# A change to a kernel

A Trainium2 kernel in raw Bass. Each change is traced through the code before it is run; then its result is given, and at the end why.

## The inputs

From the reference program:

~~~python
D_MODEL = 1024
BATCH = 1
SEQ = 1024
DEPTH = 1
CHUNK = 64
Q_BLOCK = 128
HEAD_DIM = 64
N_HEADS_FOX = 8
N_HEADS_DSA = 8
IDX_HEADS = 8
IDX_DIM = 64
TOPK_MAX = 256
ROPE_THETA = 10000.0
N_GROUPS = 4
EXPERTS_PER_GROUP = 8
N_EXPERTS = N_GROUPS * EXPERTS_PER_GROUP
TOP_K_INNER = 2
D_EXPERT = 512
EPS = 1e-6
W_FOX = N_HEADS_FOX * HEAD_DIM
W_DSA = N_HEADS_DSA * HEAD_DIM
IN_SPLITS = (W_FOX, W_FOX, W_FOX, N_HEADS_FOX,
             W_DSA, HEAD_DIM, HEAD_DIM,
             IDX_HEADS * IDX_DIM, IDX_DIM, IDX_HEADS,
             D_MODEL, D_MODEL)
IN_COLS = 3 * W_FOX + N_HEADS_FOX + W_DSA + 2 * HEAD_DIM + IDX_HEADS * IDX_DIM + IDX_DIM + IDX_HEADS + 2 * D_MODEL
POOL_WINDOWS = (2, 4, 8, 16)
POOL_GROUPS = len(POOL_WINDOWS)
POOL_WIDTH = D_MODEL // 2
POOL_GROUP_DIM = POOL_WIDTH // POOL_GROUPS
RNN_WIDTH = D_MODEL
RNN_HEADS = 16
RNN_HEAD_DIM = RNN_WIDTH // RNN_HEADS
RNN_CONV = 4
LRU_C = 8.0
D_FF = 3 * D_MODEL
FFN_CONV = 3
PLE_DIM = 256
N_BRANCH = 2
def setup_inputs(seed=0):
    out = dict(first_inputs(seed))
    for name, value in second_inputs(seed + 1).items():
        if name != "x":
            out[name + "_2"] = value
    return out
def setup_inputs(seed=0):
    import zlib
    import numpy as np
    out = dict(_drawn_inputs(seed))
    spreads = {}
    factors = {'norm1_g': 4.293,
     'b_gate': 8.0,
     'qn_fox': 8.0,
     'kn_fox': 8.0,
     'qn_dsa': 8.0,
     'kn_dsa': 8.0,
     'router_b_grp': 33.189,
     'router_b_exp': 30.842,
     'b_rg_gates_2': 21.748,
     'ffn_conv_b_2': 5.176,
     'g_ple_gate_2': 8.0,
     'g_ple_post_2': 3.818,
     'norm2_g': 3.838,
     'g_mix_pre_2': 2.877,
     'g_mix_post_2': 3.319,
     'pool_scale_2': 3.786,
     'g_ffn_post_2': 3.512}
    for name, (base, spread) in spreads.items():
        noise = np.random.default_rng([zlib.crc32(name.encode()), seed]).standard_normal(out[name].shape)
        drawn = base * np.exp(spread * noise) if base else spread * noise
        out[name] = __import__('jax').numpy.asarray(drawn.astype(out[name].dtype))
    for name, factor in factors.items():
        out[name] = (out[name] * factor).astype(out[name].dtype)
    return out
~~~

## The kernel

This version passes the check below. Parts that the changes do not touch are left out, as marked.

~~~python
from contextlib import ExitStack
import numpy as np
import concourse.bass as bass
from concourse import mybir
F32 = mybir.dt.float32
F32R = mybir.dt.float32r
BF16 = mybir.dt.bfloat16
I32 = mybir.dt.int32
ACT = mybir.ActivationFunctionType
ALU = mybir.AluOpType
AX = mybir.AxisListType
ds = bass.ds
P = 128
D = 1024
T = 1024
KD = D // P
NB = T // P
HALF = 512
# ... lines 19 to 25 left out
FE = 512
# ... lines 27 to 54 left out
VECTORS = [
    [("ada_b", 48), ("norm1_g", 8), ("norm2_g", 8), ("b_gate", 16), ("c", 8), ("g_mix_pre_2", 8),
     ("g_mix_post_2", 8), ("g_ffn_pre_2", 8), ("g_ffn_post_2", 8), ("qn_fox", 1), ("kn_fox", 1),
     ("qn_dsa", 1), ("kn_dsa", 1), ("freq", 2)],
    [("g_ple_gate_2", 8), ("g_ple_post_2", 8), ("conv_w_2", 32), ("conv_b_2", 8), ("b_rg_gates_2", 16),
     ("lru_lambda_2", 8), ("ffn_conv_b_2", 24), ("pool_scale_2", 4)],
    [("ffn_conv_w_2", 72)],
]
VROWS = [sum(n for _, n in t) for t in VECTORS]
VCOL = {}
for _t, _tile in enumerate(VECTORS):
    _at = _t * P
    for _name, _n in _tile:
        VCOL[_name] = _at
        _at += _n
C_FQ, C_FK, C_FV, C_FL, C_DQ, C_DK, C_DV, C_IQ, C_IK, C_IW, C_G = (
# ... lines 71 to 77 stand in the diff
    N0[_name] = _at
    _at += _n
N_VEC = sum(2 if n == 1 else 1 for t in VECTORS for _, n in t) + 1
def flat(ap):
    names = [f"a{i}" for i in range(len(ap.shape))]
    return ap.rearrange(f"{' '.join(names)} -> ({' '.join(names)})")
def program(nc, A, out):
    alloc = nc.alloc_sbuf_tensor_at
    sems, suffix = {}, ""
    def S(name):
        if name not in sems:
            sems[name] = nc.alloc_semaphore(name=name + suffix)
        return sems[name]
# ... lines 91 to 102 left out
    wraw = alloc("wraw", [P, 2, KD, P], F32, offset=o_raw)
    whi = alloc("whi", [P, 2, KD, P], F32R, offset=o_whi)
    wlo = alloc("wlo", [P, 2, KD, P], F32R, offset=o_wlo)
    Ah = alloc("Ah", [P, KD, T], F32R, offset=o_ah)
    Al = alloc("Al", [P, KD, T], F32R, offset=o_al)
    Bh = alloc("Bh", [P, KD, T], F32R, offset=o_bh)
    Bl = alloc("Bl", [P, KD, T], F32R, offset=o_bl)
    C = alloc("C", [P, KD, T], F32, offset=o_c)
    TT = alloc("TT", [P, 4, T], F32, offset=o_t)
# ... lines 112 to 132 left out
    def vec(name, j=0, n=1):
        return VEC[:, VCOL[name] + j:VCOL[name] + j + n]
    def vecd(name, j):
        return VEC[:, ds(j + VCOL[name], 1)]
# ... lines 137 to 166 left out
    R = lambda name, shape, off, dt=F32: alloc(name, shape, dt, offset=o_bh + 4096 + off)
# ... lines 168 to 211 left out
    RG = alloc("RG", [P, KD, T], F32, offset=o_bh)
# ... lines 213 to 221 left out
    pTh = alloc("pTh", [P, 2, T], F32R, offset=o_ah + 16384)
    pTl = alloc("pTl", [P, 2, T], F32R, offset=o_ah + 24576)
    X3 = alloc("X3", [P, KD, T], F32, offset=o_al)
    PL = RG
    assert at <= 229344, at
    acc = [nc.alloc_psum_tensor(f"acc{i}", [P, T], F32) for i in range(2)]
    XX = nc.alloc_psum_tensor("XX", [P, T], F32)
    X = [XX[:, i * HALF:(i + 1) * HALF] for i in range(2)]
    Y = nc.alloc_psum_tensor("Y", [P, T], F32)
# ... lines 231 to 242 left out
    w_land = [S("w_land0"), S("w_land1")]
    w_lo, w_used = S("w_lo"), S("w_used")
    acc_free = [S("acc_free0"), S("acc_free1")]
# ... lines 246 to 257 left out
    WPP = A["w_ple_proj_2"][0].rearrange("(k p) n -> p k n", p=P)
    landed = {}
    count = [0, 0]
    for name, n in ITEMS:
        for j in range(n):
            i = N0[name] + j
            count[i % 2] += 16 * {"keys": 2, "dviwfl": 3}.get(name, 1)
            landed[i] = count[i % 2]
# ... lines 266 to 274 left out
    def take(r):
        taken[r] += 1
        return taken[r] - 1 or None
    def product_run(pe, n0, n, ih, il, k=KD, k0=0):
        with pe.Fori(0, n // 2) as i:
            for r in range(2):
                product(pe, n0 + 2 * i + r, r, ih, il, k, k0, free=i + taken[r])
        taken[0] += n // 2
        taken[1] += n // 2
    def load(sp, n, r, src, k=KD, m=P, first=False, part=0):
        if not first:
            sp.wait_ge(w_lo, n - 1)
        sp.dma_start(wraw[:, r, 0:k, part:part + m], src).then_inc(w_land[r], 16)
    def load_run(sp, n0, n, src_of, k=KD):
        with sp.Fori(0, n // 2) as i:
            for r in range(2):
                load(sp, n0 + 2 * i + r, r, src_of(2 * i + r), k)
    def split(pool, n, r, land, k=KD, m=P, first=False):
        ch = chain(pool, "pool")
        pool.wait_ge(w_land[r], land)
        if not first:
            pool.wait_ge(w_used, n - 1)
        ch(pool.tensor_tensor(whi[:, r, 0:k, 0:m], wraw[:, r, 0:k, 0:m], one[:, 0:1].unsqueeze(2).broadcast_to([P, k, m]),
                              ALU.mult))
        pool.tensor_tensor(wlo[:, r, 0:k, 0:m], wraw[:, r, 0:k, 0:m], whi[:, r, 0:k, 0:m].bitcast(F32),
                           ALU.subtract).then_inc(w_lo, 1)
    def split_run(pool, n0, n, k=KD):
        ch = chain(pool, "pool")
        with pool.Fori(0, n // 2) as i:
            ch.enter(i, 2)
            for r in range(2):
                split(pool, n0 + 2 * i + r, r, i * 16 + landed[n0 + r], k)
            ch.leave(n // 2)
    def product(pe, n, r, ih, il, k=KD, k0=0, m=P, free=None, ready=None, after=None, ahead=None):
        pe.wait_ge(w_lo, n + 1)
        if free is not None:
            pe.wait_ge(acc_free[r], free)
        for j in range(k):
            if ahead is not None:
                ahead(j)
            if ready is not None:
                pe.wait_ge(ready[0], ready[1] + j + 1)
            for h in range(2):
                o = acc[r][0:m, h * HALF:(h + 1) * HALF]
                cols = slice(h * HALF, (h + 1) * HALF)
                pe.matmul(o, whi[:, r, j, 0:m], ih[:, k0 + j, cols], start=(j == 0), stop=False)
                pe.matmul(o, whi[:, r, j, 0:m], il[:, k0 + j, cols], start=False, stop=False)
                last = pe.matmul(o, wlo[:, r, j, 0:m], ih[:, k0 + j, cols], start=False, stop=(j == k - 1))
            if after is not None and j < k - 1:
                after(j)
        last.then_inc(w_used, 1)
        if after is not None:
            after(k - 1)
# ... lines 328 to 335 left out
    def ada_columns(pe, total, cols, n):
        pe.wait_ge(S("ada_sum"), n)
        for m in range(KD):
            last = pe.matmul(cols[:, m:m + 1], total[:, m * P:(m + 1) * P], one[:], start=True, stop=True)
# ... lines 340 to 342 left out
        ch = chain(pool, "pool")
# ... lines 344 to 351 left out
        ch(pool.affine_select(out=causb[:], in_=causb[:], compare_op=ALU.is_ge, fill=NEG, base=0,
                              pattern=[[-1, P]], channel_multiplier=1))
        ch(pool.affine_select(out=strict[:], in_=strict[:], compare_op=ALU.is_gt, fill=0.0, base=0,
                              pattern=[[1, P]], channel_multiplier=-1))
        pool.sem_inc(S("setup"), 1)
    @block.sync
    def _(sp):
# ... lines 359 to 379 left out
        sp.dma_start(tiles(x0T), C[:]).then_inc(S("x0T_st"), 16)
    @block.tensor
    def _(pe):
# ... lines 383 to 388 left out
        for m in range(KD):
            free = take(m % 2)
            if free is not None:
                pe.wait_ge(acc_free[m % 2], free)
            for b in range(NB):
                last = pe.transpose(acc[m % 2][:, b * P:(b + 1) * P], xrows[:, b, m * P:(m + 1) * P], ident[:])
            last.then_inc(S("xT_ps"), 1)
    @block.scalar
    def _(act):
        ch = chain(act, "act")
        act.wait_ge(S("setup"), 3)
        ch(act.activation(cact[:, 0, :], vec("c", 0, 8), ACT.Sigmoid))
        act.sem_inc(S("setup"), 1)
        for m in range(KD):
            act.wait_ge(S("xT_ps"), m + 1)
            ch(act.activation(C[:, m, :], acc[m % 2][:], ACT.Copy))
            act.sem_inc(acc_free[m % 2], 1)
            act.sem_inc(S("xT_done"), 1)
    @block.vector
    def _(dve):
        ch = chain(dve, "dve")
# ... lines 410 to 414 left out
        ch(dve.tensor_tensor(cact[:, 1, :], cact[:, 0, :], vec("c", 0, 8), ALU.mult))
# ... lines 416 to 421 left out
        ch(dve.tensor_tensor(MOD[:, 0:16], X[1][:, 0:16], vec("ada_b", 0, 16), ALU.add))
        ch(dve.scalar_tensor_tensor(gm[:, 0, :], MOD[:, 8:16], 1.0, vec("norm1_g", 0, 8), ALU.add, ALU.mult))
    LN_EXP = "natural_log_exp_and_others"
    def mean_square(tag, src, tmp, wait, summed=0, on_pe=False):
# ... lines 426 to 437 left out
        def _(pe):
            if not on_pe:
                pe.wait_ge(S(tag + "_sum"), KD)
            for m in range(KD if on_pe else 1):
                if on_pe:
                    pe.wait_ge(S(tag + "_sq"), m + 1)
                add_mean(pe, tmp[:, m % 2 if on_pe else 2, :], m == 0, m == KD - 1 or not on_pe,
                         tag + ("_sum" if on_pe else "_mean"))
        @block.vector
        def _(dve):
# ... lines 448 to 455 left out
            newton_step(dve, ch, tag, tmp[:, 2, :], tmp[:, 3, :])
    def add_mean(pe, squares, first, last, done):
        for h in range(2):
            ins = pe.matmul(Y[:, h * HALF:(h + 1) * HALF], meanD[:], squares[:, h * HALF:(h + 1) * HALF],
                            start=first, stop=last)
        ins.then_inc(S(done), 1)
    def root(act, tag, r, mean_done):
        ch = chain(act, "act")
        act.wait_ge(S(mean_done[0]), mean_done[1])
# ... lines 465 to 475 stand in the diff
        if dve is not None:
            dve.wait_ge(S(tag + "_hi"), m + 1)
            dve.scalar_tensor_tensor(Al[:, m, :], C[:, m, :], gain(m), Ah[:, m, :].bitcast(F32), ALU.mult, ALU.subtract)\
               .then_inc(S(tag + "_lo"), 1)
    def normed(tag, src, rstd, gain, shift, dh, dl, wait, keep=False):
        @block.vector
        def _(dve):
            ch = chain(dve, "dve")
# ... lines 484 to 486 left out
            def low(m):
                dve.wait_ge(S(tag + "_hi"), m + 1)
                if shift is None or keep:
# ... lines 490 to 502 left out
        def _(act):
            for m in range(KD):
# ... lines 505 to 507 left out
                if shift is None or keep:
# ... lines 509 to 513 left out
    mean_square("n1", C, N1T, lambda act, m: act.wait_ge(S("xT_done"), m + 1) if m else act.wait_ge(S("xT_ps"), 8),
# ... lines 515 to 521 left out
    normed("n1", C, N1T[:, 2, :], lambda m: gm[:, 0, m:m + 1], lambda m: MOD[:, m:m + 1], Ah, Al, n1_wait)
# ... lines 523 to 533 left out
    row = lambda t, j: t[:, ds(j, 1), :].rearrange("p a n -> p (a n)")
    half = lambda h: slice(HD * (h % 2), HD * (h % 2) + HD)
    G0, V0, Q0 = N0["gates"], N0["fv"], N0["qkd"]
    Q_TILES = (8, 9, 10, 11, 0, 4, 1, 5, 2, 6, 3, 7)
    two_banks = (Y, XX)
    index_units = [(j, b, e) for j in range(4) for b in range(2, NB) for e in range(2)]
    dot_pairs = [(j, b, c, min(HALF, SCW[b] - c)) for j in range(4) for b in range(2, NB) for c in range(0, SCW[b], HALF)]
# ... lines 541 to 578 left out
    def _(pool):
        for n in range(Q0 + 12):
            split(pool, n, n % 2, landed[n], m=HD + 16 if n == 5 else P, first=n < 2)
    @block.tensor
    def _(pe):
# ... lines 584 to 587 left out
        def mean_of(src, bank, done):
            for h in range(2):
                last = pe.matmul(bank[:, h * HALF:(h + 1) * HALF], meanH[:], src[:, h * HALF:(h + 1) * HALF],
                                 start=True, stop=True)
            last.then_inc(S(done), 1)
        def dots(g):
# ... lines 594 to 600 left out
            for e in range(2):
                last = pe.matmul(two_banks[g % 2][:, e * HALF:e * HALF + w], IQ[half(e), j, b * P:(b + 1) * P],
# ... lines 603 to 643 left out
        for n in range(Q0 + 12):
            product(pe, n, n % 2, Ah, Al, free=take(n % 2), ready=(S("n1_lo"), 0) if n == 0 else None,
                    m=HD + 16 if n == 5 else P, after=lambda k, n=n: between(n, k))
            if n == 5:
                pe.wait_ge(S("k_norm"), 1)
                mean_of(SQ[:, 0, :], XX, "k_norm")
        q_mean(11)
    @block.scalar
    def _(act):
        ch = chain(act, "act")
        def out_of(n, *parts):
            act.wait_ge(w_used, n + 1)
            for dst, src, func, kw in parts:
                ch(act.activation(dst, src, func, **kw))
            act.sem_inc(acc_free[n % 2], 1)
# ... lines 659 to 664 left out
        for j in range(4):
            out_of(j, copy(IQ[:, j, :], acc[j % 2][:]))
# ... lines 667 to 669 left out
        out_of(4, copy(IK[0:HD, :], acc[0][0:HD, :]), copy(KX[HD:P, :], acc[0][HD:P, :]))
# ... lines 671 to 679 left out
        out_of(5, copy(E[0:HD + 16, 5, :], acc[1][0:HD + 16, :]))
# ... lines 681 to 708 left out
        def gate(j):
            act.wait_ge(w_used, G0 + j + 1)
# ... lines 711 to 713 left out
            act.sem_inc(acc_free[j % 2], 1)
# ... lines 715 to 776 left out
        ch = chain(dve, "dve")
# ... lines 778 to 799 left out
        z, e, l, t, fz, before = (FZ[:, k, :, :] for k in (0, 1, 2, 3, 4, 5))
# ... lines 801 to 901 left out
    def _(sp):
        sp.wait_ge(S("nF_st"), 16)
        sp.wait_ge(w_used, N0["qkd"] + 12)
# ... lines 905 to 919 left out
    def _(pe):
        def scores(u):
            kind, j, b = units[u]
            for e in range(2):
                pe.wait_ge(acc_free[e], take(e))
# ... lines 925 to 978 left out
    def _(dve):
        ch = chain(dve, "dve")
        def biased(s):
# ... lines 982 to 991 left out
            dve.sem_inc(acc_free[s % 2], 1)
            dve.sem_inc(S("s_max"), 1)
        def scaled(s):
            dve.wait_ge(S("exps"), s + 1)
            ch(dve.reciprocal(rinv(s), psum(s)))
            w = SCW[units[s // 2][2]]
            dve.tensor_scalar(Pb[s % 6][:, 0:w], Pb[s % 6][:, 0:w], rinv(s), None, ALU.mult).then_inc(S("p_ready"), 1)
# ... lines 999 to 1023 left out
    def _(act):
        ch = chain(act, "act")
# ... lines 1026 to 1038 left out
        def out_of_bank(u):
            kind, j, b = units[u]
            act.wait_ge(S("pv"), u + 1)
            cols = slice((b - 3) * P, (b + 1) * P)
            dst = OF if kind == "fox" else OD
            act.activation(dst[:, j, cols], Y[:, cols], ACT.Copy).then_inc(S("o_out"), 1)
# ... lines 1045 to 1057 left out
        for j in range(8):
            src = OF if j < 4 else OD
            act.activation(Ah[:, j, :], src[:, j % 4, :], ACT.Copy).then_inc(S("o_hi"), 1)
    @block.vector
    def _(dve):
        ch = chain(dve, "dve")
# ... lines 1064 to 1069 left out
    def _(sp):
# ... lines 1071 to 1074 left out
        def gate_pair(m, r):
            for g in range(2):
                sp.dma_start(TT[:, 2 * r + g, :], gates1[ds(m * P + g * D, P), :]).then_inc(S(f"gate_in{r}"), 16)
# ... lines 1078 to 1087 left out
        sp.dma_start(C[:], tiles(x0T)).then_inc(S("x0T_in"), 16)
# ... lines 1089 to 1106 left out
    def _(dve):
        ch = chain(dve, "dve")
        with dve.Fori(0, 4) as i:
            ch.enter(i, 8)
            for r in range(2):
                m = 2 * i + r
                dve.wait_ge(S(f"gate_in{r}"), i * 32 + 32)
                for g in range(2):
                    dve.wait_ge(w_used, 2 * m + N0["proj"] + g + 1)
                    ch(dve.tensor_tensor(TT[:, 2 * r + g, :], TT[:, 2 * r + g, :], acc[g][:], ALU.mult))
                    dve.sem_inc(acc_free[g], 1)
# ... lines 1118 to 1124 left out
        for m in range(KD):
            dve.wait_ge(w_used, N0["wout"] + m + 1)
            ch(dve.scalar_tensor_tensor(C[:, m, :], acc[m % 2][:], MOD[:, 16 + m:17 + m], C[:, m, :],
                                        ALU.mult, ALU.add))
            dve.sem_inc(acc_free[m % 2], 1)
# ... lines 1130 to 1132 left out
        ch = chain(act, "act")
# ... lines 1134 to 1139 left out
    def _(sp):
        for m in range(KD):
            sp.wait_ge(S("x1_done"), m + 1)
            sp.dma_start(x1T[m * P:(m + 1) * P, :], C[:, m, :]).then_inc(S("x1T_st"), 16)
        sp.wait_ge(w_used, N0["wout"] + 8)
# ... lines 1145 to 1157 left out
        ch = chain(dve, "dve")
# ... lines 1159 to 1164 left out
    LOGITS = N_GRP + N_EXP
# ... lines 1166 to 1185 left out
    def _(pe):
        pe.wait_ge(S("rt_split"), 1)
        for j in range(KD):
            pe.wait_ge(S("n2_lo"), j + 1)
            for h in range(2):
                o, cols = Y[0:LOGITS, h * HALF:(h + 1) * HALF], slice(h * HALF, (h + 1) * HALF)
# ... lines 1192 to 1200 left out
        for b in range(NB):
            pe.wait_ge(acc_free[b % 2], take(b % 2))
# ... lines 1203 to 1216 left out
    def _(act):
        ch = chain(act, "act")
# ... lines 1219 to 1221 left out
        for b in range(NB):
            act.wait_ge(S("h2_turned"), b + 1)
            ch(act.activation(hrow[:, b, :], acc[b % 2][:], ACT.Copy))
            act.sem_inc(acc_free[b % 2], 1)
# ... lines 1226 to 1232 left out
        ch = chain(dve, "dve")
# ... lines 1234 to 1268 left out
        number, taken_by, after, before = (rNt[:, k, :] for k in range(4))
# ... lines 1270 to 1383 left out
    def _(pe):
# ... lines 1385 to 1390 left out
        def up(s):
            pe.wait_ge(S("x_lo"), s * 2 + 2)
            for k in range(UPS):
                pe.wait_ge(S("up_lo"), s * UPS + k + 1)
                for h in range(2):
                    o, cols = acc[0][:, h * FE:(h + 1) * FE], slice(h * FE, (h + 1) * FE)
# ... lines 1397 to 1405 left out
        def down(s):
            pe.wait_ge(S("h_lo"), s + 1)
            pe.wait_ge(S("y_out"), s + 1)
            for j in range(4):
                q = UPS + j
                pe.wait_ge(S("down_lo"), s * 4 + j + 5)
                for h in range(2):
                    o, cols = acc[1][:, h * HALF:(h + 1) * HALF], slice(h * HALF, (h + 1) * HALF)
# ... lines 1414 to 1431 left out
    def _(act):
# ... lines 1433 to 1449 left out
        def result(s):
            act.wait_ge(S("down_used"), s * 4 + 8)
            act.wait_ge(S("ys_free"), s + 1)
            act.activation(YO[:], acc[1][:], ACT.Copy).then_inc(S("y_out"), 1)
        def slot(s, first=False, last=False):
# ... lines 1455 to 1458 left out
            act.activation(SG[:], acc[0][:, 0:FE], ACT.Silu).then_inc(S("silu"), 1)
# ... lines 1460 to 1465 left out
            act.activation(HTh[:], Y[:, 0:HALF].rearrange("p (m n) -> p m n", m=4), ACT.Copy).then_inc(S("h_hi"), 1)
# ... lines 1467 to 1473 left out
        slot(end, last=True)
# ... lines 1475 to 1478 left out
    def _(dve):
# ... lines 1480 to 1493 left out
        def place(s):
            dve.wait_ge(S("ys_free"), s + 1)
            dve.tensor_copy(IDD[:], DST[:, ds(s, 1)]).then_inc(S("slot_dst"), 1)
# ... lines 1497 to 1503 left out
        def slot(s, first=False, last=False):
# ... lines 1505 to 1508 left out
            dve.tensor_tensor(Hm[:], SG[:], acc[0][:, FE:], ALU.mult).then_inc(S("hidden"), 1)
            rows_lo(s + 1)
            if not last:
                dve.wait_ge(S("xs_in"), s * 16 + 32)
                dve.tensor_copy(IDC[:], IDX[:, ds(s + 2, 1)]).then_inc(S("slot_rows"), 1)
# ... lines 1514 to 1524 left out
        slot(end, last=True)
        place(end)
    def sum_rows(dve, b):
        ch = chain(dve, "dve")
# ... lines 1529 to 1544 left out
    lasting = [n for n in sems if n.startswith(("w_", "acc_free", "y_in")) or n in ("x1T_in", "y_sum", "act_step", "dve_step", "pool_step")]
# ... lines 1546 to 1552 left out
    def raw_out(act, g):
        act.wait_ge(w_used, N0["pool"] + g + 1)
        chain(act, "act")(act.activation(UP[:, g, :], acc[g % 2][:], ACT.Copy))
        act.sem_inc(acc_free[g % 2], 1)
        act.sem_inc(S("u_out"), 1)
    @block.sync
    def _(sp):
# ... lines 1560 to 1562 left out
        for m in range(KD):
            sp.wait_ge(S("x2_done"), m + 1)
            sp.dma_start(x2T[m * P:(m + 1) * P, :], C[:, m, :]).then_inc(S("x2T_st"), 16)
# ... lines 1566 to 1581 left out
        ch = chain(pool, "pool")
# ... lines 1583 to 1613 left out
    def _(act):
        ch = chain(act, "act")
# ... lines 1616 to 1619 left out
        for m in range(KD):
            if m >= 2:
                act.wait_ge(S("n3_sum"), m - 1)
            act.activation(TT[:, m % 2, :], C[:, m, :], ACT.Square).then_inc(S("n3_sq"), 1)
# ... lines 1624 to 1630 left out
        ch = chain(dve, "dve")
# ... lines 1632 to 1652 left out
    def _(pe):
        product_run(pe, N0["pool"] + 2, 10, Ah, Al)
        with pe.Fori(0, 8) as j:
# ... lines 1656 to 1659 left out
            for g in range(2):
                for h in range(2):
                    o = Y[:, h * HALF:(h + 1) * HALF] if g == 0 else X[h][:]
                    cols = slice(h * HALF, (h + 1) * HALF)
# ... lines 1664 to 1677 left out
    def _(act):
        ch = chain(act, "act")
# ... lines 1680 to 1686 left out
        def gate_tile(j, r):
            act.wait_ge(S("gate_raw"), 2 * j + r + 1)
            ch(act.activation(TT[:, 2 + r, :], TT[:, 2 + r, :], ACT.Sigmoid))
            act.dma_start(gates2[ds(j * 2 * P + r * P, P), :], TT[:, 2 + r, :]).then_inc(S(f"gates2_st{r}"), 16)
# ... lines 1691 to 1712 left out
            act.sem_inc(S("mult"), 1)
# ... lines 1714 to 1721 left out
        for j in range(KD):
# ... lines 1723 to 1726 left out
            act.activation(Bh[:, j, :], C[:, j, :], ACT.Copy).then_inc(S("lru_hi"), 1)
# ... lines 1728 to 1731 left out
    def _(dve):
        ch = chain(dve, "dve")
# ... lines 1734 to 1749 left out
        for j in range(8):
            r = j % 2
            dve.wait_ge(w_used, N0["rx"] + j + 1)
            x, u = C[:, j, :], TT[:, 2 + r, :]
            ch(dve.tensor_tensor(u, acc[r][:], R3, ALU.mult))
            dve.sem_inc(acc_free[r], 1)
# ... lines 1756 to 1771 left out
        def low(j):
            weights = bdr[:, :, ds(j, 1), :].rearrange("p g a n -> p g (a n)")
# ... lines 1774 to 1777 left out
            ch(dve.tensor_tensor(Bh[:, 1, :], row(C, j), Bh[:, 0, :].bitcast(F32), ALU.subtract))
            dve.sem_inc(S("xc_lo"), 1)
        def gate_raw(j, r):
            dve.wait_ge(w_used, 2 * j + N0["g2"] + r + 1)
            dve.wait_ge(S(f"gates2_st{r}"), j * 16 + 16)
            ch(dve.tensor_tensor(TT[:, 2 + r, :], acc[r][:], R3, ALU.mult))
            dve.sem_inc(acc_free[r], 1)
            dve.sem_inc(S("gate_raw"), 1)
        def tile(j, last):
            gate_raw(j, 0)
            dve.wait_ge(S("ri"), j + 2)
            x = row(C, j)
            ch(dve.tensor_scalar(RZ, RZ, sp8[:, 0, ds(j, 1)], None, ALU.mult))
# ... lines 1791 to 1802 left out
            gate_raw(j, 1)
# ... lines 1804 to 1813 left out
        for j in range(KD):
            g = j - 4
            if g >= 0:
                dve.wait_ge(w_used, N0["pw_rg"] + 2 * g + 1)
                ch(dve.tensor_scalar(TT[:, 2, :], acc[0][:], vec("pool_scale_2", g), None, ALU.mult))
                dve.sem_inc(acc_free[0], 1)
# ... lines 1820 to 1824 left out
            dve.wait_ge(w_used, n + 1)
            ch(dve.tensor_tensor(u, acc[r][:], R3, ALU.mult))
            dve.sem_inc(acc_free[r], 1)
            dve.sem_inc(S("rg_raw"), 1)
            dve.wait_ge(S("rg_out"), j + 1)
            ch(dve.tensor_tensor(C[:, j, :], C[:, j, :], u, ALU.mult))
            dve.sem_inc(S("lru_out"), 1)
            dve.wait_ge(S("lru_hi"), j + 1)
            ch(dve.tensor_tensor(Cl[:, j, :], C[:, j, :], Bh[:, j, :].bitcast(F32), ALU.subtract))
# ... lines 1834 to 1840 left out
    def _(sp):
        def weights(m):
            load(sp, 2 * m + N0["mix"], 0, WPO[:, :, ds(m * P, P)], k=4)
            load(sp, 2 * m + N0["mix"] + 1, 1, WRO[:, :, ds(m * P, P)])
        def gate_pair(m, r):
            for g in range(2):
                sp.dma_start(TT[:, 2 * r + g, :], gates2[ds(m * P + g * D, P), :]).then_inc(S(f"gate_in{r}"), 16)
# ... lines 1848 to 1859 left out
        load_run(sp, N0["wo"], 8, lambda m: WO[:, :, ds(m * P, P)])
        sp.wait_ge(w_used, N0["mix"] + 16)
# ... lines 1862 to 1864 left out
    def _(pool):
        ch = chain(pool, "pool")
        with pool.Fori(0, 8) as i:
            ch.enter(i, 2)
            for r in range(2):
                split(pool, N0["mix"] + 2 * i + r, r, i * 16 + landed[N0["mix"] + r], (4, 8)[r])
            ch.leave(8)
        split_run(pool, N0["wo"], 8)
    @block.tensor
    def _(pe):
        pe.wait_ge(S("py_lo"), 4)
        product(pe, N0["mix"], 0, Bl, Bl2, 4, free=take(0))
        product(pe, N0["mix"] + 1, 1, Bh, Cl, free=take(1), ready=(S("lru_lo"), 0))
        with pe.Fori(0, 7) as m:
            product(pe, 2 * m + N0["mix"] + 2, 0, Bl, Bl2, 4, free=m + taken[0])
            product(pe, 2 * m + N0["mix"] + 3, 1, Bh, Cl, free=m + taken[1])
        taken[0] += 7
        taken[1] += 7
        product(pe, N0["wo"], 0, Ah, Al, free=take(0), ready=(S("merged"), 0))
        product(pe, N0["wo"] + 1, 1, Ah, Al, free=take(1))
        product_run(pe, N0["wo"] + 2, 6, Ah, Al)
    @block.vector
    def _(dve):
        ch = chain(dve, "dve")
        with dve.Fori(0, 4) as i:
            ch.enter(i, 8)
            for r in range(2):
                m = 2 * i + r
                dve.wait_ge(S(f"gate_in{r}"), i * 32 + 32)
                for g in range(2):
                    dve.wait_ge(w_used, 2 * m + N0["mix"] + g + 1)
                    ch(dve.tensor_tensor(TT[:, 2 * r + g, :], TT[:, 2 * r + g, :], acc[g][:], ALU.mult))
                    dve.sem_inc(acc_free[g], 1)
# ... lines 1898 to 1900 left out
                ch(dve.tensor_tensor(row(Al, m), TT[:, 2 * r, :], row(Ah, m).bitcast(F32), ALU.subtract))
# ... lines 1902 to 1904 left out
    def _(act):
        ch = chain(act, "act")
        with act.Fori(0, 4) as i:
            for r in range(2):
                m = 2 * i + r
                act.wait_ge(S("merge_sum"), m + 1)
                act.activation(row(Ah, m), TT[:, 2 * r, :], ACT.Copy).then_inc(S("merge_hi"), 1)
    def after_product(tag, n0, gain, residual_in, stored, result, *split):
        def copied(act, m):
            act.wait_ge(w_used, n0 + m + 1)
            ch = chain(act, "act")
            ch(act.activation(C[:, m, :], acc[m % 2][:], ACT.Copy))
            act.sem_inc(acc_free[m % 2], 1)
        mean_square(tag, C, TT, copied)
        finish(tag, gain, residual_in, stored, result, *split)
    def finish(tag, gain, residual_in, stored, result, next_weights, split_as=None, split_gain=None):
        @block.vector
        def _(dve):
            ch = chain(dve, "dve")
            dve.wait_ge(S(residual_in), 16)
            for m in range(KD + 1):
                if m < KD:
                    ch(dve.scalar_tensor_tensor(C[:, m, :], C[:, m, :], vec(gain, m), TT[:, 2, :], ALU.mult, ALU.mult))
                    ch(dve.tensor_tensor(C[:, m, :], C[:, m, :], RG[:, m, :], ALU.add))
# ... lines 1929 to 1932 left out
        def _(sp):
            next_weights(sp)
            for m in range(KD):
                sp.wait_ge(S(tag + "_added"), m + 1)
                sp.dma_start(result[m * P:(m + 1) * P, :], C[:, m, :]).then_inc(S(stored), 16)
    def first_up(sp):
        for r in range(2):
            load(sp, N0["ffn0"] + r, r, WUP[:, :, r * D_FF:r * D_FF + P])
    after_product("n4", N0["wo"], "g_mix_post_2", "x2T_in", "x3T_st", x3T, first_up, "n5", lambda m: vec("g_ffn_pre_2", m))
    gain5 = lambda m: vec("g_ffn_pre_2", m)
    R5 = TT[:, 3, :]
    @block.scalar
    def _(act):
        for m in range(KD):
# ... lines 1947 to 1950 left out
            act.activation(TT[:, m % 2, :], C[:, m, :], ACT.Square).then_inc(S("n5_sq"), 1)
        root(act, "n5", R5, ("n5_sum", KD))
    @block.tensor
    def _(pe):
        def after(j):
            pe.wait_ge(S("n5_sq"), j + 1)
            add_mean(pe, TT[:, j % 2, :], j == 0, j == KD - 1, "n5_sum")
        product(pe, N0["ffn0"], 0, Ah, Al, free=take(0), ready=(S("n5_lo"), 0), after=after)
    CH = D_FF // D
    p_banks = (XX, Y)
    for c in range(CH):
        n0 = N0[f"ffn{c}"]
        @block.sync
        def _(sp):
            with sp.Fori(0 if c else 1, 8) as j:
                for r in range(2):
                    load(sp, n0 + 2 * j + r, r, WUP[:, :, ds(j * P + (c * D + r * D_FF), P)])
            if c < CH - 1:
                load_run(sp, n0 + 16, 8, lambda m: WDN[:, c * KD:(c + 1) * KD, ds(m * P, P)])
            else:
                for m in range(KD):
                    load(sp, n0 + 16 + m, m % 2, WDN[:, c * KD:(c + 1) * KD, m * P:(m + 1) * P])
                    if m == 1:
                        sp.wait_ge(w_used, n0 + 16)
# ... lines 1975 to 1981 stand in the diff
            split_run(pool, n0, 24)
        @block.tensor
        def _(pe):
            if c == 0:
                product(pe, n0 + 1, 1, Ah, Al, free=take(1))
                product_run(pe, n0 + 2, 14, Ah, Al)
            else:
                product_run(pe, n0, 16, Ah, Al)
            product(pe, n0 + 16, 0, Bh, Bl, free=take(0), ready=(S("hid_lo"), 8 * c))
# ... lines 1991 to 1996 left out
            product(pe, n0 + 17, 1, Bh, Bl, free=take(1))
            product_run(pe, n0 + 18, 6, Bh, Bl)
        @block.vector
        def _(dve):
            ch = chain(dve, "dve")
            if c == 0:
                newton_step(dve, ch, "n5", R5, TT[:, 2, :])
            with dve.Fori(0, 4) as i:
                ch.enter(i, 14)
                for r in range(2):
                    j = 2 * i + r
                    g, u = TT[:, 2 * r, :], TT[:, 1, :]
                    dve.wait_ge(w_used, 2 * j + n0 + 1)
                    ch(dve.tensor_tensor(u, acc[0][:], R5, ALU.mult))
                    dve.sem_inc(acc_free[0], 1)
# ... lines 2012 to 2018 left out
                    dve.wait_ge(w_used, 2 * j + n0 + 2)
                    ch(dve.tensor_tensor(u, acc[1][:], R5, ALU.mult))
                    dve.sem_inc(acc_free[1], 1)
# ... lines 2022 to 2030 left out
            if c < CH - 1:
                with dve.Fori(0, 4) as i:
                    ch.enter(i, 2)
                    for r in range(2):
                        m = 2 * i + r
                        dve.wait_ge(w_used, m + n0 + 17)
                        if c == 0:
                            ch(dve.tensor_copy(row(C, m), acc[r][:]))
                        else:
                            ch(dve.tensor_tensor(row(C, m), acc[r][:], row(C, m), ALU.add))
                        dve.sem_inc(acc_free[r], 1)
                    ch.leave(4)
            else:
                for m in range(KD):
                    dve.wait_ge(w_used, m + n0 + 17)
                    ch(dve.tensor_tensor(C[:, m, :], acc[m % 2][:], C[:, m, :], ALU.add))
                    dve.sem_inc(acc_free[m % 2], 1)
                    dve.sem_inc(S("down"), 1)
                    if m == 0:
                        for k in range(2):
                            dve.wait_ge(S("p_hi"), k + 1)
                            ch(dve.tensor_tensor(pTl[:, k, :], p_banks[k][:], pTh[:, k, :].bitcast(F32), ALU.subtract))
                            dve.sem_inc(S("p_lo"), 1)
                    if m:
# ... lines 2055 to 2059 left out
                        dve.sem_inc(S("n6_sum"), 1)
        @block.scalar
        def _(act):
            ch = chain(act, "act")
            with act.Fori(0, 4) as i:
                ch.enter(i, 2)
                for r in range(2):
                    j = 2 * i + r
                    act.wait_ge(S("conv"), j + 8 * c + 1)
                    ch(act.activation(TT[:, 2 * r, :], TT[:, 2 * r, :], ACT.Gelu_apprx_tanh))
                    act.sem_inc(S("gelu"), 1)
                    act.wait_ge(S("hid"), j + 8 * c + 1)
# ... lines 2072 to 2084 stand in the diff
        def square_mean(j):
            pe.wait_ge(S("n7_sq"), j + 1)
            add_mean(pe, TT[:, j % 2, :], j == 0, j == KD - 1, "n7_sum")
        def turn(m):
            pe.wait_ge(S("result"), m + 1)
            if m >= 2:
                pe.wait_ge(S("out_row"), m - 1)
# ... lines 2092 to 2112 stand in the diff
        ch = chain(act, "act")
        for k in range(2):
            act.wait_ge(S("p_turned"), k + 1)
            act.activation(pTh[:, k, :], p_banks[k][:], ACT.Copy).then_inc(S("p_hi"), 1)
        act.preload_act_table_set(LN_EXP)
        for m in range(KD):
            act.wait_ge(S("down"), m + 1)
            if m >= 2:
# ... lines 2121 to 2127 stand in the diff
        plep_out(1)
        root(act, "n6", R6, ("n6_mean", 1))
        plep_out(2)
        plep_out(3)
        for m in range(KD):
            if m < 4:
                plep_out(m + 4)
            act.wait_ge(S("n6_added"), m + 1)
            split_rows("n7", m, act=act, gain=gain7)
            if m >= 2:
                act.wait_ge(S("n7_sum"), m - 1)
            act.activation(TT[:, m % 2, :], C[:, m, :], ACT.Square).then_inc(S("n7_sq"), 1)
            if m >= 4:
                for p in (2 * m - 8, 2 * m - 7):
                    ch(act.activation(BG[:, p, :], PL[:, p, :], ACT.Square))
                    act.sem_inc(S("n8_sq"), 1)
        root(act, "n7", R7, ("n7_sum", KD))
        root(act, "n8", R8, ("n8_mean", 1))
        def turned_out(m):
            act.wait_ge(S("out_turned"), m + 1)
            if m >= 4:
                act.wait_ge(S(f"out_st{m % 4}"), 16)
            ch(act.activation(rows_out(m), p_banks[m % 2][:], ACT.Copy))
# ... lines 2151 to 2159 stand in the diff
        ch = chain(dve, "dve")
# ... lines 2161 to 2172 stand in the diff
                split_rows("n7", m - 1, dve=dve, gain=gain7)
        def square_sum(p):
            dve.wait_ge(S("n8_sq"), p + 1)
# ... lines 2176 to 2202 stand in the diff
            sp.wait_ge(S("out_row"), m + 1)
            sp.dma_start(OUT[:, :, m * P:(m + 1) * P], rows_out(m).rearrange("p (b n) -> p b n", b=NB))\
              .then_inc(S(f"out_st{m % 4}"), 16)
        for r in range(4):
            sp.wait_ge(S(f"out_st{r}"), 32)
    stage.close()
_INS = ['x', 'c', 'positions', 'ada_w', 'ada_b', 'norm1_g', 'norm2_g', 'w_in', 'b_fgt', 'b_gate', 'qn_fox',
        'kn_fox', 'qn_dsa', 'kn_dsa', 'w_proj_fox', 'w_proj_dsa', 'w_out', 'router_w_grp', 'router_b_grp',
        'router_w_exp', 'router_b_exp', 'exp_w1', 'exp_w3', 'exp_w2', 'p_2', 'g_mix_pre_2', 'g_mix_post_2',
        'w_in_2', 'pool_w_2', 'pool_scale_2', 'w_pool_out_2', 'conv_w_2', 'conv_b_2', 'w_rg_gates_2',
        'b_rg_gates_2', 'lru_lambda_2', 'w_rg_out_2', 'w_o_2', 'g_ffn_pre_2', 'g_ffn_post_2', 'w_up_2',
        'ffn_conv_w_2', 'ffn_conv_b_2', 'w_down_2', 'g_ple_gate_2', 'w_ple_gate_2', 'w_ple_proj_2',
        'g_ple_post_2']
# ... lines 2216 to 2239 left out
~~~

## The check

Each version is built for the chip and then run in the instruction-level simulator with its race detector on. The run must end, and the outputs must be finite and agree with the reference within bounds. A version can fail by a data race, a semaphore race, a deadlock, NaN or inf, wrong values, a read of memory that it has not written, or a refusal by the build. The simulator fills memory that was never written with NaN and refuses most reads of bytes that still belong to an earlier tile.

## Change 1, to the kernel above

~~~diff
--- before.py
+++ after.py
@@ -71,7 +71,7 @@
     0, 512, 1024, 1536, 1544, 2056, 2120, 2184, 2696, 2760, 2768)
 ITEMS = [("iq", 4), ("keys", 1), ("dviwfl", 1), ("gates", 16), ("fv", 4), ("qkd", 12), ("proj", 16), ("wout", 8),
          ("pool", 4), ("rx", 8), ("g2", 16), ("rg", 4), ("pw_rg", 8), ("mix", 16), ("wo", 8),
-         ("ffn0", 24), ("ffn1", 24), ("ffn2", 24), ("plep", 8), ("pleg", 8)]
+         ("ffn0", 24), ("ffn1", 24), ("ffn2", 24), ("plep", 2), ("pleg", 8)]
 N0 = {}
 _at = 0
 for _name, _n in ITEMS:
@@ -465,11 +465,11 @@
         ch(act.activation(r, Y[:], ACT.Ln, bias=eps[:]))
         ch(act.activation(r, r, ACT.Exp, scale=-0.5))
         act.sem_inc(S(tag + "_root"), 1)
-    def newton_step(dve, ch, tag, r, t):
+    def newton_step(dve, ch, tag, r, t, to=None):
         dve.wait_ge(S(tag + "_root"), 1)
         ch(dve.scalar_tensor_tensor(t, r, -0.5, r, ALU.mult, ALU.mult))
         ch(dve.scalar_tensor_tensor(t, Y[:], EPS, t, ALU.add, ALU.mult))
-        ch(dve.scalar_tensor_tensor(r, t, 1.5, r, ALU.add, ALU.mult))
+        ch(dve.scalar_tensor_tensor(r if to is None else to, t, 1.5, r, ALU.add, ALU.mult))
     def split_rows(tag, m, act=None, dve=None, gain=None):
         if act is not None:
             act.activation(Ah[:, m, :], C[:, m, :], ACT.Copy, scale=gain(m)).then_inc(S(tag + "_hi"), 1)
@@ -1975,7 +1975,10 @@
                         sp.dma_start(PR[:], A["p_2"][0, 0].rearrange("(b p) n -> p b n", p=P)).then_inc(S("p_in"), 16)
                     for b in ((), (), (), (0, 1), (2, 3), (4, 5), (6,), (7,))[m]:
                         sp.dma_start(X3[:, b, :], x3T[b * P:(b + 1) * P, :]).then_inc(S("x3T_in"), 16)
-                load_run(sp, N0["plep"], 8, lambda m: WPP[:, :, ds(m * P, P)], k=2)
+                for t in range(2):
+                    sp.wait_ge(w_lo, N0["plep"] + t - 1)
+                    sp.dma_start(wraw[:, t, :, :].rearrange("p (k m) n -> p k (m n)", k=2),
+                                 WPP[:, :, t * HALF:(t + 1) * HALF]).then_inc(w_land[t], 16)
                 load_run(sp, N0["pleg"], 8, lambda m: WPG[:, :, ds(m * P, P)])
         @block.gpsimd
         def _(pool):
@@ -2072,13 +2075,16 @@
                     act.activation(row(Bh, j), TT[:, 2 * r, :], ACT.Copy).then_inc(S("hid_hi"), 1)
                 ch.leave(4)
     gain7 = lambda m: vec("g_ple_gate_2", m)
+    TURNS = ((), (), (), (), (0, 1), (2, 3), (4,), (5, 6, 7))
     R6, R7 = TT[:, 2, :], TT[:, 3, :]
     S8, R8 = BG[:, 0, :], BG[:, 1, :]
     rows_out = lambda m: BG[:, 4 + m % 4, :]
     OUT = out[0].rearrange("(b p) n -> p b n", p=P)
     @block.gpsimd
     def _(pool):
-        split_run(pool, N0["plep"], 8, k=2)
+        split(pool, N0["plep"], 0, landed[N0["plep"]])
+        pool.wait_ge(S("n6_sum"), KD)
+        split(pool, N0["plep"] + 1, 1, landed[N0["plep"] + 1])
         split_run(pool, N0["pleg"], 8)
     @block.tensor
     def _(pe):
@@ -2092,21 +2098,36 @@
             for b in range(NB):
                 last = pe.transpose(p_banks[m % 2][:, b * P:(b + 1) * P], C[:, m, b * P:(b + 1) * P], ident[:])
             last.then_inc(S("out_turned"), 1)
+        def embedded(m):
+            t, i = m // 4, m % 4
+            if i == 0:
+                pe.wait_ge(w_lo, N0["plep"] + t + 1)
+            pe.wait_ge(acc_free[m % 2], take(m % 2))
+            for k in range(2):
+                for h in range(2):
+                    o, cols = acc[m % 2][:, h * HALF:(h + 1) * HALF], slice(h * HALF, (h + 1) * HALF)
+                    pe.matmul(o, whi[:, t, 4 * k + i, :], pTh[:, k, cols], start=(k == 0), stop=False)
+                    pe.matmul(o, whi[:, t, 4 * k + i, :], pTl[:, k, cols], start=False, stop=False)
+                    last = pe.matmul(o, wlo[:, t, 4 * k + i, :], pTh[:, k, cols], start=False, stop=(k == 1))
+            last.then_inc(S("embedded"), 1)
+            if i == 3:
+                pe.sem_inc(w_used, 1)
         pe.wait_ge(S("p_lo"), 2)
-        for m in range(2):
-            product(pe, N0["plep"] + m, m, pTh, pTl, 2, free=take(m))
+        embedded(0)
+        embedded(1)
         pe.wait_ge(S("n6_sum"), KD)
         add_mean(pe, TT[:, 2, :], True, True, "n6_mean")
-        product_run(pe, N0["plep"] + 2, 6, pTh, pTl, 2)
+        for m in range(2, KD):
+            embedded(m)
         pe.wait_ge(S("n6_root_used"), 1)
         product(pe, N0["pleg"], 0, Ah, Al, free=take(0), ready=(S("n7_lo"), 0), after=square_mean)
-        product(pe, N0["pleg"] + 1, 1, Ah, Al, free=take(1))
-        pe.wait_ge(S("n8_sum"), 1)
-        pe.wait_ge(S("n7_root_used"), 1)
-        add_mean(pe, S8, True, True, "n8_mean")
-        for m in range(2, KD):
+        for m in range(1, KD):
             product(pe, N0["pleg"] + m, m % 2, Ah, Al, free=take(m % 2))
-            for t in ((), (), (), (0,), (1, 2), (3,), (4, 5), (6, 7))[m]:
+            if m == 2:
+                pe.wait_ge(S("n8_sum"), 1)
+                pe.wait_ge(S("n7_root_used"), 1)
+                add_mean(pe, S8, True, True, "n8_mean")
+            for t in TURNS[m]:
                 turn(t)
     @block.scalar
     def _(act):
@@ -2121,7 +2142,7 @@
                 act.wait_ge(S("n6_sum"), m - 1)
             act.activation(TT[:, m % 2, :], C[:, m, :], ACT.Square).then_inc(S("n6_sq"), 1)
         def plep_out(m):
-            act.wait_ge(w_used, N0["plep"] + m + 1)
+            act.wait_ge(S("embedded"), m + 1)
             ch(act.activation(PL[:, m, :], acc[m % 2][:], ACT.Copy))
             act.sem_inc(acc_free[m % 2], 1)
         plep_out(0)
@@ -2151,9 +2172,9 @@
             act.sem_inc(S("out_row"), 1)
         for m in range(KD):
             act.wait_ge(S("gate_raw4"), m + 1)
-            ch(act.activation(TT[:, m % 2, :], TT[:, m % 2, :], ACT.Sigmoid))
+            ch(act.activation(TT[:, m % 3, :], TT[:, m % 3, :], ACT.Sigmoid))
             act.sem_inc(S("ple_gate"), 1)
-            for t in ((), (), (), (0,), (1, 2), (3,), (4, 5), (6, 7))[m]:
+            for t in TURNS[m]:
                 turned_out(t)
     @block.vector
     def _(dve):
@@ -2161,12 +2182,12 @@
         dve.wait_ge(S("n6_sq"), KD)
         ch(dve.tensor_tensor(TT[:, 2, :], TT[:, 2, :], TT[:, 1, :], ALU.add))
         dve.sem_inc(S("n6_sum"), 1)
-        newton_step(dve, ch, "n6", R6, TT[:, 3, :])
+        newton_step(dve, ch, "n6", R6, TT[:, 3, :], XX[:])
         dve.sem_inc(S("n6_root_used"), 1)
         dve.wait_ge(S("x3T_in"), 16 * KD)
         for m in range(KD + 1):
             if m < KD:
-                ch(dve.scalar_tensor_tensor(C[:, m, :], C[:, m, :], vec("g_ffn_post_2", m), R6, ALU.mult, ALU.mult))
+                ch(dve.scalar_tensor_tensor(C[:, m, :], C[:, m, :], vec("g_ffn_post_2", m), XX[:], ALU.mult, ALU.mult))
                 ch(dve.tensor_tensor(C[:, m, :], C[:, m, :], X3[:, m, :], ALU.add))
                 dve.sem_inc(S("n6_added"), 1)
             if m:
@@ -2176,27 +2197,43 @@
             ch(dve.tensor_tensor(S8, S8, BG[:, p, :], ALU.add))
         def gate_raw(m):
             dve.wait_ge(w_used, N0["pleg"] + m + 1)
-            ch(dve.tensor_tensor(TT[:, m % 2, :], acc[m % 2][:], R7, ALU.mult))
+            ch(dve.tensor_tensor(TT[:, m % 3, :], acc[m % 2][:], R7, ALU.mult))
             dve.sem_inc(acc_free[m % 2], 1)
             dve.sem_inc(S("gate_raw4"), 1)
-        for p in range(1, 5):
+        def scaled(m):
+            ch(dve.scalar_tensor_tensor(PL[:, m, :], PL[:, m, :], vec("g_ple_post_2", m), R8, ALU.mult, ALU.mult))
+        def result(m):
+            dve.wait_ge(S("ple_gate"), m + 1)
+            ch(dve.tensor_tensor(PL[:, m, :], PL[:, m, :], TT[:, m % 3, :], ALU.mult))
+            ch(dve.tensor_tensor(C[:, m, :], C[:, m, :], PL[:, m, :], ALU.add))
+            dve.sem_inc(S("result"), 1)
+        for p in (1, 2):
             square_sum(p)
         newton_step(dve, ch, "n7", R7, TT[:, 2, :])
         dve.sem_inc(S("n7_root_used"), 1)
         gate_raw(0)
-        for p in range(5, KD):
+        for p in (3, 4, 5):
+            square_sum(p)
+        gate_raw(1)
+        for p in (6, 7):
             square_sum(p)
         dve.sem_inc(S("n8_sum"), 1)
-        gate_raw(1)
+        gate_raw(2)
         newton_step(dve, ch, "n8", R8, BG[:, 2, :])
-        for m in range(KD):
-            ch(dve.scalar_tensor_tensor(PL[:, m, :], PL[:, m, :], vec("g_ple_post_2", m), R8, ALU.mult, ALU.mult))
-            dve.wait_ge(S("ple_gate"), m + 1)
-            ch(dve.tensor_tensor(PL[:, m, :], PL[:, m, :], TT[:, m % 2, :], ALU.mult))
-            ch(dve.tensor_tensor(C[:, m, :], C[:, m, :], PL[:, m, :], ALU.add))
-            dve.sem_inc(S("result"), 1)
-            if m + 2 < KD:
-                gate_raw(m + 2)
+        for m in range(2):
+            scaled(m)
+            result(m)
+        scaled(2)
+        gate_raw(3)
+        result(2)
+        for m in range(3, KD):
+            if m > 3:
+                gate_raw(m)
+            if m == 3:
+                scaled(m)
+            result(m)
+            if m + 1 < KD:
+                scaled(m + 1)
     @block.sync
     def _(sp):
         for m in range(KD):
~~~

### Trace

1. The hunks, in order.
 - `ITEMS`: "plep" goes from 8 tiles to 2, so N0["pleg"] = N0["plep"] + 2 and the tile numbers in `w_lo` and `w_used` shrink by six.
 - `newton_step` gains `to`.
 - SP: two loads fill all eight rows of wraw[:, t] from WPP.
 - Pool: two full splits, the second behind `n6_sum`.
 - PE: `embedded(m)` replaces `product`, with a new semaphore `embedded`, `pe.sem_inc(w_used, 1)` twice, the n8 mean after pleg product 2, and turns from `TURNS`.
 - Act: `plep_out` waits on `embedded`; sigmoid uses TT[:, m % 3]; turned_out follows `TURNS`.
 - DVE: the n6 root goes to XX; gate_raw uses TT[:, m % 3]; `scaled` and `result` are reordered.

2. Parity and landing counts. Every item group ahead of plep sums to an even count (4+1+1, then even groups), so N0["plep"] is even. plep+0 uses slot 0, plep+1 slot 1, and pleg+0 slot 0 again. Each tile adds 16 to its `w_land`, and the one new `dma_start` per tile gives 16. `landed` agrees.

3. Load layout. The source is [128, 2, 512]. The destination wraw[:, t] as "p (k m) n -> p k (m n)" with k=2 puts column block i of half k at row 4k+i. `embedded` reads `whi[:, t, 4 * k + i, :]`, so m=5 gives t=1, i=1, rows 1 and 5: output columns 640 to 767, as needed. Load t=0 waits `w_lo` >= plep-1, which means the split of plep-2, the last reader of wraw slot 0, is done. Load t=1 waits plep. pleg+0's load waits plep+1. All three close.

4. Legal operands for XX. The third Newton operation reads t and r in SBUF and writes XX in fp32. Later, `C[:, m, :]` with `XX[:]` is one PSUM input and one SBUF input. The Trainium skill's PSUM page allows VectorE one PSUM tensor input and 4-byte writes, so the build has no reason here to refuse.

5. Is XX still in use? It held p transposed. ScalarE copied it (`p_hi`), and the DVE subtraction preceding `p_lo` comes earlier in the chained DVE code. Its next writer is turn(0), behind `result` >= 1, after every n6_added multiply. add_mean for n7 writes Y, another pair of banks, and still waits `n6_root_used`. No overlap.

6. TT rows. Row 2 is last read as R6 in the n6 Newton step, then serves as scratch for n7. gate_raw(2) writes it after that step. gate_raw(3) writes row 0 and stands after result(0); gate_raw(4) writes row 1 after result(1); gate_raw(5) writes row 2 after result(2). ScalarE's sigmoid lies between `gate_raw4` and `ple_gate`. The three-way rotation holds.

7. scaled and result. scaled(0), result(0), scaled(1), result(1), scaled(2), gate_raw(3), result(2), scaled(3), result(3), scaled(4), and so on to scaled(7), result(7). Each index occurs once.

8. Does the new order deadlock? PE runs pleg 0, 1, 2. Product 2 needs gate_raw(0), which needs only n7. PE then waits `n8_sum`, which follows gate_raw(1), and product 1 is already issued. gate_raw(2) follows and product 2 is done. turn(0) and turn(1) after product 4 need results 1 and 2, with sigmoids 0 and 1 available. turn(2) after product 5 needs out_row 1, which follows sigmoid 4; gate_raw(4) needs product 4 and result(3). Both are available. turn(4) after product 6 needs out_row 3, hence sigmoid 5 and product 5. In the last trip turn(5) needs out_row 4, turn(6) out_row 5 after sigmoid 6, and turn(7) out_row 6 after sigmoid 7, whose product 7 precedes. No cycle.

9. plep progress. embedded(0) and embedded(1) use accumulators 0 and 1, then PE waits `n6_sum`. Pool's second split waits the same eight increments, which come from DVE without needing plep+1. embedded(4) waits `w_lo` >= plep+2. `take` is called eight times, matched by eight plep_out increments. This runs.

10. Overlaid memory. pTh is at o_ah+16384, which is Ah rows 4 and 5. split_rows(4) on ScalarE follows plep_out(7) at m=3, which waited `embedded` >= 8. PL overlays Bh; plep_out(0) waits `embedded` >= 1 and matmuls complete in program order, so the down products are past. Both close.

11. Who frees whi now? In `product` the increment rides on the matmul: `last.then_inc(w_used, 1)`. In `embedded` it is
 `last.then_inc(S("embedded"), 1)`
 `if i == 3: pe.sem_inc(w_used, 1)`.
 The second is a separate semaphore instruction, with no wait on `embedded` between. The Trainium skill's PSUM page says a sequencer instruction waits only for earlier ones to be dispatched, and that an increment trailing a matmul is no completion signal. ScalarE and DVE also use `sem_inc`, but after `ch(...)`, the chain with its own step semaphore; its body is left out. PE has no such chain here.

12. Does anyone rely on that increment? After embedded(3) `w_used` reaches plep+1. Pool's split of pleg+0, n = plep+2, waits `w_used` >= n-1 = plep+1, then writes `whi[:, 0, 0:8, :]` and `wlo[:, 0, ...]`. The last matmuls of embedded(3) read whi and wlo slot 0, rows 3 and 7. Pool's other waits include `w_land[0]`, met through `w_lo` without PE, and `n6_sum`, met before embedded(2) is even issued. Nothing orders these matmul reads before the Pool writes. The same holds after embedded(7): `w_used` = plep+2 releases the split of pleg+1 into slot 1.

13. Could `embedded` give the order indirectly? It goes only to ScalarE's plep_out. Pool waits on nothing ScalarE signals from there. The gap stays open.

14. Weighing. Layout, counts, TT rotation, XX and the wait graph all hold. The remaining fault is the detached `w_used` increment: Pool's rewrite of whi and wlo is unordered against PE's final reads. The doubt is whether the builder's `sem_inc` on PE waits for earlier matmuls, which no printed line shows. The forecast is a data race on whi/wlo slot 0 at the split of the first pleg tile.

Verdict before the run: it fails with a data race (chance of passing: 40 in 100).

### Result

The version failed with a data race.

~~~text
RaceCondition: Single-core race (core 0)
WRITE(whi_50) without proper synchronization with prior op READ(whi_50) which is PE instruction #13550, but this WRITE is only synchronized with PE instructions through #13543.
Prior Instruction I-17905 :  PE Matmult out=[dt.float32@acc0_set+512:[[1024, 128], [1, 512]]] in=[dt.float32r@pTl_166_set+512:[[2048, 128], [1, 512]], dt.float32r@whi_50_set+256:[[2048, 128], [1, 128]]] start_tensor_calc=False stop_tensor_calc=False tile_size=(128, 128) tile_position=(0, 0) 
Current Instruction I-17849 :  PL TensorTensor wait:S[w_used]>=R[Pool_tmp_17846] out=[dt.float32r@whi_50_set:[[2048, 128], [1, 1024]]] in=[dt.float32@wraw_49_set:[[2048, 128], [1, 1024]], dt.float32@one_74_set:[[1, 128], [0, 8], [0, 128]]] op=AluOpType.mult  update:S[pool_step]++1
~~~

## Trying a fix

Step 11 found it. Pool's I-17849 writes whi slot 0 for pleg's first tile; PE #13550 is embedded(2)'s pTl matmul reading row 2. The detached `pe.sem_inc(w_used, 1)` does not cover the matmuls of embedded(2) and embedded(3), and synchronization stops at #13543. A matmul must carry both `w_used` increments.

~~~diff
--- before.py
+++ after.py
@@ -2110,7 +2110,5 @@
                     pe.matmul(o, whi[:, t, 4 * k + i, :], pTl[:, k, cols], start=False, stop=False)
                     last = pe.matmul(o, wlo[:, t, 4 * k + i, :], pTh[:, k, cols], start=False, stop=(k == 1))
-            last.then_inc(S("embedded"), 1)
-            if i == 3:
-                pe.sem_inc(w_used, 1)
+            last.then_inc(w_used if i == 3 else S("embedded"), 1)
         pe.wait_ge(S("p_lo"), 2)
         embedded(0)
@@ -2143,5 +2141,8 @@
             act.activation(TT[:, m % 2, :], C[:, m, :], ACT.Square).then_inc(S("n6_sq"), 1)
         def plep_out(m):
-            act.wait_ge(S("embedded"), m + 1)
+            if m % 4 == 3:
+                act.wait_ge(w_used, N0["plep"] + m // 4 + 1)
+            else:
+                act.wait_ge(S("embedded"), m - m // 4 + 1)
             ch(act.activation(PL[:, m, :], acc[m % 2][:], ACT.Copy))
             act.sem_inc(acc_free[m % 2], 1)
~~~

The last matmuls of embedded(3) and embedded(7) now complete before Pool may rewrite either slot. The risk is the split count: `embedded` rises at m = 0, 1, 2, 4, 5, 6, and ScalarE waits for 1 to 6 there, while m = 3 and 7 wait for plep+1 and plep+2 in `w_used`. Both waits are met by PE in order, so no cycle arises. A later fault in the reordered tail could still have been hidden, though steps 5 to 8 support it. Chance of passing: 87 in 100.

The patched version passed the check.

The run confirms that the race is gone and that no later fault shows in the reordered tail; the patched version was not run on a chip. The patch cures the fault and gives up no overlap; only `embedded` stops counting every tile. "A matmul must carry both `w_used` increments" is too strong: a PE wait for `embedded` at m + 1 before the separate increment would likely order it too, untested.

## Why change 1 failed

The deciding rule is the Trainium skill's PSUM page: the sequencer waits only for earlier instructions to be dispatched, so an increment on a trailing sequencer instruction, with no wait for the matmul and no drain before it, is no completion signal. `wlo` is exposed likewise, though no message reports it. A chip could also overwrite weights still queued for use. Before the change, `last.then_inc(w_used, 1)` in `product` protected both, as matmuls complete in program order.

The trace in hindsight. Steps 11 and 12 decided it: the detached increment, and Pool's split of pleg+0 waiting only for N0["plep"]+1. Step 12 named rows 3 and 7 of `embedded(3)`, which are exposed too, so it is incomplete rather than wrong.

Step 8 is false in "which needs only n7": `gate_raw(0)` also waits `w_used` for pleg product 0 and stands behind `square_sum(2)`, which needs `n8_sq` at 3. The deadlock verdict survives.

Step 14's doubt, whether `sem_inc` on PE waits for earlier matmuls, is settled by the message: it does not in the checker. The patched version keeps the layout, the XX root and the TT rotation, so those closures hold in the simulator.

To carry over. When a change replaces a helper that signals by `then_inc` on its last matmul, check that every semaphore releasing its operands is still attached to the last matmul that reads them or to a later one, or is raised only after a wait for that matmul's completion or a drain. A separate `sem_inc` on PE with no such wait or drain before it does not show that the matmuls have read their weights.
